# Running the first PEER expert blocks of both layers during routing: 8 in layer 0, 20 in layer 1

A Trainium2 kernel in raw Bass, reviewed for correctness before it was run.

## The reference

~~~python
import math
import jax, jax.numpy as jnp
from jax import lax
import numpy as np
D_MODEL = 1024
BATCH = 1
SEQ = 256
DEPTH = 2
N_ATTN_HEADS = 8
HEAD_DIM = 64
ATTN_WIDTH = N_ATTN_HEADS * HEAD_DIM
CONV_WIDTH = D_MODEL - ATTN_WIDTH
CONV_GROUPS = 8
MIX_WIDTH = ATTN_WIDTH + CONV_WIDTH
CONV_KERNEL = 31
IDX_HEADS = 8
IDX_DIM = 64
TOPK_KEYS = 256
ROPE_THETA = 500000.0
ROPE_DIM = HEAD_DIM // 4
Q_BLOCK = 128
PEER_HEADS = 8
PEER_KEYS = 128
PEER_EXPERTS = PEER_KEYS * PEER_KEYS
PEER_QDIM = 256
PEER_TOPK = 16
PEER_BLOCK = 128
NORM_EPS = 1e-6
IN_SIZES = (ATTN_WIDTH, ATTN_WIDTH, ATTN_WIDTH, IDX_HEADS * IDX_DIM, IDX_DIM, IDX_HEADS, 2 * CONV_WIDTH)
IN_COLS = 3 * ATTN_WIDTH + IDX_HEADS * IDX_DIM + IDX_DIM + IDX_HEADS + 2 * CONV_WIDTH
kernel_name = "hymba_dsa_conformer_peer_trunk"
F32 = jnp.float32
def rms_norm(x, gain=None, eps=NORM_EPS):
    xf = x.astype(F32)
    y = xf * lax.rsqrt(jnp.mean(xf * xf, axis=-1, keepdims=True) + eps)
    if gain is not None:
        y = y * gain.astype(F32)
    return y.astype(x.dtype)
def layer_norm(x, gain, bias, eps=NORM_EPS):
    xf = x.astype(F32)
    mu = jnp.mean(xf, axis=-1, keepdims=True)
    var = jnp.mean(jnp.square(xf - mu), axis=-1, keepdims=True)
    y = (xf - mu) * lax.rsqrt(var + eps) * gain.astype(F32) + bias.astype(F32)
    return y.astype(x.dtype)
def rope_tables(positions):
    inv_freq = jnp.power(jnp.float32(ROPE_THETA), -jnp.arange(0, ROPE_DIM, 2, dtype=F32) / ROPE_DIM)
    ang = positions.astype(F32)[..., None] * inv_freq
    return jnp.cos(ang)[:, :, None, :], jnp.sin(ang)[:, :, None, :]
def partial_rope(x, cos, sin):
    half = ROPE_DIM // 2
    x1, x2, xp = x[..., :half], x[..., half:ROPE_DIM], x[..., ROPE_DIM:]
    c = cos.astype(x.dtype)
    s = sin.astype(x.dtype)
    return jnp.concatenate([x1 * c - x2 * s, x2 * c + x1 * s, xp], axis=-1)
def split_offsets():
    return [int(v) for v in np.cumsum(np.array(IN_SIZES))[:-1]]
def dsa_attention(q, k, v, q_idx, k_idx, w_idx):
    B, T = q.shape[0], q.shape[1]
    n_sel = min(TOPK_KEYS, T // 4)
    nb = T // Q_BLOCK
    def to_blocks(a):
        return jnp.swapaxes(a.reshape((B, nb, Q_BLOCK) + a.shape[2:]), 0, 1)
    starts = jnp.arange(nb, dtype=jnp.int32) * Q_BLOCK
    kpos = jnp.arange(T, dtype=jnp.int32)
    idx_scale = IDX_DIM ** -0.5
    w_scale = IDX_HEADS ** -0.5
    attn_scale = HEAD_DIM ** -0.5
    k_idx_f = k_idx.astype(F32)
    def block(args):
        qb, qib, wb, start = args
        qpos = start + jnp.arange(Q_BLOCK, dtype=jnp.int32)
        causal = kpos[None, :] <= qpos[:, None]
        dots = jnp.einsum('bqhd,bkd->bqhk', qib.astype(F32), k_idx_f) * idx_scale
        score = jnp.einsum('bqh,bqhk->bqk', wb.astype(F32) * w_scale, jax.nn.relu(dots))
        score = jnp.where(causal[None], score, -jnp.inf)
        _, sel = lax.top_k(score, n_sel)
        valid = sel <= qpos[None, :, None]
        kg = jax.vmap(lambda kb, ib: kb[ib])(k, sel)
        vg = jax.vmap(lambda vb, ib: vb[ib])(v, sel)
        logits = jnp.einsum('bqhd,bqnhd->bhqn', qb.astype(F32), kg.astype(F32)) * attn_scale
        logits = jnp.where(valid[:, None], logits, -jnp.inf)
        p = jax.nn.softmax(logits, axis=-1)
        o = jnp.einsum('bhqn,bqnhd->bqhd', p, vg.astype(F32))
        return o.astype(q.dtype)
    out = lax.map(block, (to_blocks(q), to_blocks(q_idx), to_blocks(w_idx), starts))
    return jnp.swapaxes(out, 0, 1).reshape(B, T, N_ATTN_HEADS, HEAD_DIM)
def conformer_conv(u, w_dw, b_dw, ln_g, ln_b):
    a, g = jnp.split(u, 2, axis=-1)
    h = a * jax.nn.sigmoid(g)
    h = lax.conv_general_dilated(
        h, w_dw[:, None, :].astype(h.dtype), window_strides=(1,),
        padding=((CONV_KERNEL - 1, 0),), dimension_numbers=('NWC', 'WIO', 'NWC'),
        feature_group_count=CONV_WIDTH) + b_dw.astype(h.dtype)
    h = layer_norm(h, ln_g, ln_b)
    return jax.nn.silu(h)
def peer_ffn(h, w_q, sub_keys, exp_u, exp_v):
    B, T, D = h.shape
    nb = T // PEER_BLOCK
    half = PEER_QDIM // 2
    hb = jnp.swapaxes(h.reshape(B, nb, PEER_BLOCK, D), 0, 1)
    def block(xb):
        q = (xb @ w_q).reshape(B, PEER_BLOCK, PEER_HEADS, 2, half)
        s = jnp.einsum('bthpd,hpnd->bthpn', q.astype(F32), sub_keys.astype(F32))
        s1, i1 = lax.top_k(s[..., 0, :], PEER_TOPK)
        s2, i2 = lax.top_k(s[..., 1, :], PEER_TOPK)
        cand = (s1[..., :, None] + s2[..., None, :]).reshape(B, PEER_BLOCK, PEER_HEADS, PEER_TOPK * PEER_TOPK)
        cand_idx = (i1[..., :, None] * PEER_KEYS + i2[..., None, :]).reshape(B, PEER_BLOCK, PEER_HEADS, PEER_TOPK * PEER_TOPK)
        top_s, pos = lax.top_k(cand, PEER_TOPK)
        e = jnp.take_along_axis(cand_idx, pos, axis=-1)
        g = jax.nn.softmax(top_s, axis=-1)
        u = exp_u[e]
        act = jax.nn.gelu(jnp.einsum('btd,bthkd->bthk', xb.astype(F32), u.astype(F32)), approximate=False)
        coef = (g * act).astype(xb.dtype)
        vv = exp_v[e]
        return jnp.einsum('bthk,bthkd->btd', coef, vv)
    out = lax.map(block, hb)
    return jnp.swapaxes(out, 0, 1).reshape(B, T, D)
def setup_inputs(seed: int = 0) -> dict:
    key = jax.random.key(seed)
    ks = jax.random.split(key, 24)
    n = jax.random.normal
    L, D = DEPTH, D_MODEL
    x = n(ks[0], (BATCH, SEQ, D), F32)
    c = n(ks[1], (BATCH, D), F32)
    positions = jnp.broadcast_to(jnp.arange(SEQ, dtype=jnp.int32)[None, :], (BATCH, SEQ))
    w_ada = n(ks[2], (L, D, 6 * D), F32) * (0.5 * D ** -0.5)
    b_ada = n(ks[3], (L, 6 * D), F32) * 0.02
    w_in = n(ks[4], (L, D, IN_COLS), F32) * D ** -0.5
    q_norm_g = 1.0 + 0.02 * n(ks[5], (L, HEAD_DIM), F32)
    k_norm_g = 1.0 + 0.02 * n(ks[6], (L, HEAD_DIM), F32)
    idx_k_ln_g = 1.0 + 0.02 * n(ks[7], (L, IDX_DIM), F32)
    idx_k_ln_b = 0.02 * n(ks[8], (L, IDX_DIM), F32)
    conv_dw = n(ks[9], (L, CONV_KERNEL, CONV_WIDTH), F32) * CONV_KERNEL ** -0.5
    conv_b = 0.02 * n(ks[10], (L, CONV_WIDTH), F32)
    conv_ln_g = 1.0 + 0.02 * n(ks[11], (L, CONV_WIDTH), F32)
    conv_ln_b = 0.02 * n(ks[12], (L, CONV_WIDTH), F32)
    out_g_attn = 1.0 + 0.02 * n(ks[13], (L, ATTN_WIDTH), F32)
    out_g_conv = 1.0 + 0.02 * n(ks[14], (L, CONV_WIDTH), F32)
    w_out = n(ks[15], (L, MIX_WIDTH, D), F32) * MIX_WIDTH ** -0.5
    peer_wq = n(ks[16], (L, D, PEER_HEADS * PEER_QDIM), F32) * D ** -0.5
    peer_sub_keys = n(ks[17], (L, PEER_HEADS, 2, PEER_KEYS, PEER_QDIM // 2), F32) * (PEER_QDIM // 2) ** -0.5
    peer_u = n(ks[18], (L, PEER_EXPERTS, D), F32) * D ** -0.5
    peer_v = n(ks[19], (L, PEER_EXPERTS, D), F32) * PEER_HEADS ** -0.5
    return {"x": x, "c": c, "positions": positions, "w_ada": w_ada, "b_ada": b_ada,
            "w_in": w_in, "q_norm_g": q_norm_g, "k_norm_g": k_norm_g,
            "idx_k_ln_g": idx_k_ln_g, "idx_k_ln_b": idx_k_ln_b, "conv_dw": conv_dw,
            "conv_b": conv_b, "conv_ln_g": conv_ln_g, "conv_ln_b": conv_ln_b,
            "out_g_attn": out_g_attn, "out_g_conv": out_g_conv, "w_out": w_out,
            "peer_wq": peer_wq, "peer_sub_keys": peer_sub_keys, "peer_u": peer_u,
            "peer_v": peer_v}
def reference(x, c, positions, w_ada, b_ada, w_in, q_norm_g, k_norm_g, idx_k_ln_g,
              idx_k_ln_b, conv_dw, conv_b, conv_ln_g, conv_ln_b, out_g_attn, out_g_conv,
              w_out, peer_wq, peer_sub_keys, peer_u, peer_v):
    B, T, D = x.shape
    cos, sin = rope_tables(positions)
    c_act = jax.nn.silu(c)
    offs = split_offsets()
    for l in range(DEPTH):
        mod = (c_act @ w_ada[l] + b_ada[l])[:, None, :]
        sh1, sc1, g1, sh2, sc2, g2 = jnp.split(mod, 6, axis=-1)
        h = rms_norm(x) * (1.0 + sc1) + sh1
        proj = h @ w_in[l]
        q, k, v, qi, ki, wi, cu = jnp.split(proj, offs, axis=-1)
        q = partial_rope(rms_norm(q.reshape(B, T, N_ATTN_HEADS, HEAD_DIM), q_norm_g[l]), cos, sin)
        k = partial_rope(rms_norm(k.reshape(B, T, N_ATTN_HEADS, HEAD_DIM), k_norm_g[l]), cos, sin)
        v = v.reshape(B, T, N_ATTN_HEADS, HEAD_DIM)
        qi = partial_rope(qi.reshape(B, T, IDX_HEADS, IDX_DIM), cos, sin)
        ki = partial_rope(layer_norm(ki, idx_k_ln_g[l], idx_k_ln_b[l])[:, :, None, :], cos, sin)[:, :, 0, :]
        attn = dsa_attention(q, k, v, qi, ki, wi).reshape(B, T, ATTN_WIDTH)
        conv = conformer_conv(cu, conv_dw[l], conv_b[l], conv_ln_g[l], conv_ln_b[l])
        mixed = jnp.concatenate([rms_norm(attn, out_g_attn[l]), rms_norm(conv, out_g_conv[l])], axis=-1)
        x = x + g1 * (mixed @ w_out[l])
        h2 = rms_norm(x) * (1.0 + sc2) + sh2
        x = x + g2 * peer_ffn(h2, peer_wq[l], peer_sub_keys[l], peer_u[l], peer_v[l])
    return x
_drawn_inputs = setup_inputs
def setup_inputs(seed=0):
    import zlib
    import numpy as np
    out = dict(_drawn_inputs(seed))
    spreads = {}
    factors = {'q_norm_g': 6.37,
     'k_norm_g': 6.756,
     'idx_k_ln_g': 2.854,
     'idx_k_ln_b': 3.391,
     'conv_b': 3.435,
     'conv_ln_g': 4.477,
     'conv_ln_b': 4.922,
     'out_g_attn': 5.047,
     'out_g_conv': 4.95}
    for name, (base, spread) in spreads.items():
        noise = np.random.default_rng([zlib.crc32(name.encode()), seed]).standard_normal(out[name].shape)
        drawn = base * np.exp(spread * noise) if base else spread * noise
        out[name] = __import__('jax').numpy.asarray(drawn.astype(out[name].dtype))
    for name, factor in factors.items():
        out[name] = (out[name] * factor).astype(out[name].dtype)
    return out
~~~

## The kernel before

This version passed the check below.

Parts that the change does not touch are left out, as marked.

~~~python
from contextlib import ExitStack
import numpy as np
import concourse.bass as bass
from concourse import mybir
F32 = mybir.dt.float32
F32R = mybir.dt.float32r
BF16 = mybir.dt.bfloat16
I32 = mybir.dt.int32
U32 = mybir.dt.uint32
ALU = mybir.AluOpType
ACT = mybir.ActivationFunctionType
AX = mybir.AxisListType
P = 128
NORM_EPS = 1e-6
ROPE_THETA = 500000.0
PEER_TOPK = 16
NEG = -1.0e30
TAKEN = -3.0e38
RING = 7
WSLOTS = 3
class Chain:
    def __init__(self, eng, step_sem):
        self.eng, self.step_sem, self.count = eng, step_sem, {}
        self.i, self.per, self.start = None, {}, {}
    def lag(self, ins):
        self(ins, wait=False)
        if self.count[self.step_sem] > 1:
            self.eng.wait_ge(self.step_sem, self.count[self.step_sem] - 1)
    def settle(self):
        self.eng.wait_ge(self.step_sem, self.count[self.step_sem])
    def __call__(self, ins, sem=None, wait=True):
        s = self.step_sem if sem is None else sem
# ... lines 33 to 35 left out
        if wait:
            self.eng.wait_ge(s, n if self.i is None else n + self.i * self.per[s])
    def enter(self, i, per):
        self.i, self.per, self.start = i, per, dict(self.count)
# ... lines 40 to 44 left out
def plan(depth):
# ... lines 46 to 59 left out
    for l in range(depth):
# ... lines 61 to 65 left out
            for q in range(2):
                job("hT", l, t, q)
        block("cu1", l)
        job("cv", l, 2)
        job("cv", l, 3)
        block("cu0", l)
        job("cv", l, 0)
        job("cv", l, 1)
        for name in ("qi", "ki", "q", "k", "v"):
            block(name, l)
            for t in range(2):
                job(name, l, t)
        job("iT", l, 0)
        job("iT", l, 1)
        job("kiT", l)
        for n in range(6):
            job("dot", l, n)
        for t in range(2):
            for name in ("qT", "kT"):
                job(name, l, t)
        for t in range(2):
            job("cT", l, t)
        job("S", l, 0)
        for n in range(6):
            for m in LOGITS_AHEAD[n]:
                job("S", l, m)
            if l == 0:
                ada(ADA_ATTENTION[n])
            job("PT", l, n)
            if n == 3:
                block("out", l, 0)
                block("out", l, 1)
                out_tile(l, 0)
        out_tile(l, 1)
        for q in range(2):
            job("h2T", l, 0, q)
        block("sk", l)
        for n in range(4):
            job("skT", l, n)
        for q in range(2):
            job("h2T", l, 1, q)
        mid = ADA_MID if l == 0 else [[], [], [], []]
        for b in range(4):
            block("wq", l, b)
            job("qp", l, b, 0)
            job("qp", l, b, 1)
            ada(mid[b] if more or l else [])
            if b:
                job("s", l, b - 1, 0)
                job("s", l, b - 1, 1)
        job("s", l, 3, 0)
        job("s", l, 3, 1)
        if more:
            ada(ADA_TAIL)
        job("eT", l, 0)
        job("eT", l, 1)
    return seq
CAND_ROWS = [(0, 0, 1, 16), (16, 1, 3, 8), (40, 4, 4, 4), (56, 8, 8, 1)]
NCAND = 64
EARLY = (0, 16)
LOGITS_AHEAD = [[1], [2], [3], [4, 5], [], []]
ADA_ATTENTION = [[(0, 4), (0, 5)], [(0, 6), (0, 7)], [(0, 8)], [(0, 9)], [], []]
ADA_MID = [[(0, 10)], [(0, 11), (1, 0)], [(1, 1), (1, 2)], [(1, 3)]]
ADA_TAIL = [(1, b) for b in range(4, 12)]
def trunk(nc, x, c, positions, w_ada, b_ada, w_in, q_norm_g, k_norm_g, idx_k_ln_g, idx_k_ln_b,
          conv_dw, conv_b, conv_ln_g, conv_ln_b, out_g_attn, out_g_conv, w_out, peer_wq,
          peer_sub_keys, peer_u, peer_v, out):
    _, T, D = x.shape
    L = w_ada.shape[0]
    DH = q_norm_g.shape[1]
    TAPS, CW = conv_dw.shape[1:]
    AW = out_g_attn.shape[1]
    NH = AW // DH
    NI = NH
    ROT = DH // 4
    HALF = ROT // 2
    KT = D // P
    CT = CW // P
    HP = peer_sub_keys.shape[1]
    NK = peer_sub_keys.shape[3]
    SEL = min(256, T // 4)
    CU0 = 3 * AW + NI * DH + DH + NI
    assert (T, D, NH, DH, CW, NK, HP) == (256, 1024, 8, 64, 512, 128, 8) and L == 2
    seq = plan(L)
    blocks = [n for kind, n in seq if kind == "block"]
    jobs = [n for kind, n in seq if kind == "job"]
    job_at = {n: i for i, n in enumerate(jobs)}
    block_at = {n: i for i, n in enumerate(blocks)}
    last_job, cur = {}, None
    for kind, n in seq:
        if kind == "block":
            cur = n
        elif n[0] == "out":
            last_job[("out", n[1], n[2])] = n
        elif cur is not None and (n[0] == cur[0] or (cur[0][:2] == "cu" and n[0] == "cv")
                                  or (cur[0], n[0]) in (("sk", "skT"), ("wq", "qp"))):
            last_job[cur] = n
    scratch = nc.dram_tensor("mod_rows", [L, 6 * D], F32, kind="Internal").ap()
    with ExitStack() as ctx:
        def sb(name, shape, dt=F32):
            return ctx.enter_context(nc.sbuf_tensor(name, shape, dt))
        def sem(name):
            return ctx.enter_context(nc.semaphore(name))
        xs = sb("xs", [P, 2, D])
        h2hi = sb("h2hi", [P, KT, T], F32R)
        h2lo = sb("h2lo", [P, KT, T], F32R)
        u_raw = sb("u_raw", [P, 2, D])
        v_raw = sb("v_raw", [P, 2, D])
        uT_hi = sb("uT_hi", [P, KT, P], F32R)
        uT_lo = sb("uT_lo", [P, KT, P], F32R)
        v_hi = sb("v_hi", [P, 2, D], F32R)
        v_lo = sb("v_lo", [P, 2, D], F32R)
        c_hi = sb("c_hi", [P, 2, T], F32R)
        c_lo = sb("c_lo", [P, 2, T], F32R)
        gel = sb("gel", [P, 2, T])
        ident = sb("ident", [P, P])
        iota = sb("iota", [P, P])
        row_start = sb("row_start", [P, 16])
        tri = sb("tri", [P, P])
# ... lines 185 to 217 left out
        MODA = top[0]
# ... lines 219 to 230 left out
        PW = 34 * DH
# ... lines 232 to 242 left out
        HCW = TAPS - 1 + T
# ... lines 244 to 266 left out
        ps = ctx.enter_context(nc.psum_tensor("ps", [P, 8, 512], F32))
# ... lines 268 to 311 left out
        silu_done = sem("silu_done")
        mixed_ready = sem("mixed_ready")
        mixedT_ready = sem("mixedT_ready")
        xmid_ready = sem("xmid_ready")
        skT_ready = sem("skT_ready")
        h2_ready = sem("h2_ready")
        h2T_ready = sem("h2T_ready")
        qpT_ready = sem("qpT_ready")
        s_ready = sem("s_ready")
        gexp_in = sem("gexp_in")
        gexp_done = sem("gexp_done")
        sel_ready = sem("sel_ready")
        selT_ready = sem("selT_ready")
        hot_ready = sem("hot_ready")
        hot2_ready = sem("hot2_ready")
        hot2_cast = sem("hot2_cast")
        gated = sem("gated")
        gate_mm = sem("gate_mm")
        gate_stored = sem("gate_stored")
        gate_scaled = sem("gate_scaled")
        u_landed = [sem(f"u_landed{s}") for s in range(2)]
        v_landed = [sem(f"v_landed{s}") for s in range(2)]
        uT_turned = sem("uT_turned")
        uThi_done = sem("uThi_done")
        uTlo_done = sem("uTlo_done")
        uT_copied = sem("uT_copied")
        vhi_done = sem("vhi_done")
        vlo_done = sem("vlo_done")
        act_mm = sem("act_mm")
        gelu_done = sem("gelu_done")
        c_done = sem("c_done")
        y_mm = sem("y_mm")
        x_done = sem("x_done")
        out_stored = sem("out_stored")
        def bank(name):
            n = job_at[name]
            return n % RING, n // RING + 1
        def wait_full(eng, name):
            b, n = bank(name)
            eng.wait_ge(full[b], n)
            return ps[:, b, :]
        cand_start = [at + (a - a0) * nb for at, a0, na, nb in CAND_ROWS for a in range(a0, a0 + na)]
        mod_order = [(n[1], n[2]) for n in blocks if n[0] == "ada"]
        BT = 4
        NBATCH = T // BT
        NSTEP = NK
        def tile_steps(eng, chain, per, step, first, last):
            step(first, first)
            step(first + 1, first + 1)
            with eng.Fori(0, (last - first - 4) // 4) as i:
                if chain is not None:
                    chain.enter(i, per)
                for u in range(4):
                    step(i * 4 + (first + 2 + u), first + 2 + u)
                if chain is not None:
                    chain.leave((last - first - 4) // 4)
            step(last - 2, last - 2)
            step(last - 1, last - 1)
        def early_steps(eng, l, step):
            with eng.Fori(0, EARLY[l] // 4 - 1) as i:
                for u in range(4):
                    step(i * 4 + u, u)
            for k in range(EARLY[l] - 4, EARLY[l]):
                step(k, k)
        def brow(n):
            s = n % WSLOTS
            return v_raw[0:1, s // 2, (s % 2) * 512:(s % 2) * 512 + 512]
        def stage(m):
            return gel[:, m % 2, 0:P]
        def loads(l, j, k):
            if isinstance(j, int):
                return 16 * ((l * NSTEP + j) // 2 + 1)
            return (j - k % 2) * 8 + 16 * (l * NSTEP // 2 + 1)
        scaled_before = [NBATCH * sum(e > 0 for e in EARLY[:l]) for l in range(L)]
        early_before = [sum(EARLY[:l]) for l in range(L)]
        def early_uT(buf, k, q):
            return buf[:, k % 2, q * 512:q * 512 + 512]
        def hot_rows(k):
            raw = (u_raw, v_raw)[k % 4 // 2]
            return raw[:, k % 2, :].rearrange("p (r t i) -> p r t i", r=2, t=BT)
        def hot_picks(k):
            return (gel, bias)[k % 2].rearrange("p a t -> p (a t)").bitcast(BF16).rearrange(
                "p (r i t) -> p r i t", r=2, t=BT)
        def lagged_batches(eng, ahead, after, lag):
            for k in range(lag):
                ahead(k, k * BT, k)
            with eng.Fori(0, NBATCH // 8 - 1) as i:
                for k in range(8):
                    ahead(i * 8 + (k + lag), i * (8 * BT) + (k + lag) * BT, k + lag)
                    after(i * 8 + k, i * (8 * BT) + k * BT, k)
            for k in range(NBATCH - 8, NBATCH):
                if k + lag < NBATCH:
                    ahead(k + lag, (k + lag) * BT, k + lag)
                after(k, k * BT, k)
        def gate_batches(eng, batch):
            with eng.Fori(0, NBATCH // 8) as i:
                for k in range(8):
                    batch(i * 8 + k, i * (8 * BT) + k * BT, k)
        block_ctx = ctx.enter_context(nc.Block())
        @block_ctx.sync
        def _(sp):
            sp.dma_start(ccol[:, :], c[0, :].rearrange("(p k) -> p k", k=KT)).then_inc(c_landed, 16)
            sp.dma_start(xs[:, :, :], x[0].rearrange("(a p) d -> p a d", p=P)).then_inc(x_landed, 16)
            def load_block(n):
                name = blocks[n]
                slot = n % WSLOTS
                if n >= WSLOTS:
                    b, k = bank(last_job[blocks[n - WSLOTS]])
                    sp.wait_ge(full[b], k)
                w = wring[:, slot, :].rearrange("p (k n) -> p k n", k=KT)
                l = name[1]
                got = w_in_slot[slot]
                win = w_in[l].rearrange("(k p) n -> p k n", p=P)
                if name[0] == "ada":
                    src = w_ada[l].rearrange("(p k) n -> p k n", k=KT)[:, :, name[2] * 512:name[2] * 512 + 512]
                    sp.dma_start(w, src).then_inc(got, 16)
                    sp.dma_start(brow(n), b_ada[l:l + 1, name[2] * 512:name[2] * 512 + 512]).then_inc(got, 16)
                    return
                if name[0] in ("q", "k", "v", "qi"):
                    a = {"q": 0, "k": 1, "v": 2, "qi": 3}[name[0]] * AW
                    pieces = [(w, win[:, :, a:a + 512])]
# ... lines 433 to 448 left out
            for l in range(L):
                while n < len(blocks) and (blocks[n][1] == l or blocks[n][0] == "ada"):
                    if l and n == block_at[("cu1", l)]:
                        sp.wait_ge(c_done, l * NSTEP)
                    load_block(n)
                    n += 1
                def load_u(j, k):
                    if l or k >= 2:
                        sp.wait_ge(uT_turned, (j + l * NSTEP) * 2 - 2)
                    sp.dma_start(u_raw[:, k % 2, :],
                                 peer_u[l, bass.ds(j * P, P), :]).then_inc(u_landed[k % 2], 16)
                def load_v(j, k):
                    if l or k >= 2:
                        sp.wait_ge(vlo_done, j + (l * NSTEP - 1))
                    sp.dma_start(v_raw[:, k % 2, :],
                                 peer_v[l, bass.ds(j * P, P), :]).then_inc(v_landed[k % 2], 16)
                def load_experts(j, k):
                    if k != early or not early:
                        load_u(j, k)
                    load_v(j, k)
                early = EARLY[l]
                if early:
                    early_steps(sp, l, load_u)
# ... lines 472 to 480 left out
        def _(pool):
# ... lines 482 to 513 left out
            for l in range(L):
# ... lines 515 to 559 left out
                def early_lo(j, k):
                    jj = j + l * NSTEP
                    for q in range(2):
                        pool.wait_ge(uT_copied, j * 2 + (2 * early_before[l] + q + 1))
                        pool.tensor_tensor(early_uT(v_lo, k, q), early_uT(v_raw, k, q),
                                           early_uT(v_hi, k, q).bitcast(F32),
                                           ALU.subtract).then_inc(uTlo_done, 1)
                if EARLY[l]:
                    early_steps(pool, l, early_lo)
                if l == 0:
# ... lines 570 to 581 left out
        def _(pe):
# ... lines 583 to 631 left out
            for l in range(L):
# ... lines 633 to 691 left out
                def values(n):
                    t, heads, nk = DOTS[n]
                    pe.wait_ge(ptT_ready, 6 * l + n + 1)
                    if heads[0] == 0 and (l or t):
                        pe.wait_ge(pv_free, 2 * l + t)
                    for i, h in enumerate(heads):
# ... lines 698 to 723 left out
                            ada(*a)
                    pe.wait_ge(exp_ready, 6 * l + n + 1)
                    turn4(("PT", l, n), [ex[:, n % 2, i * P:(i + 1) * P] for i in range(4)])
                    if n == 3:
                        for blk in range(2):
                            w_out_blocks.append(use_block("out", l, blk))
                        out_tile(0)
                values(5)
                out_tile(1)
                turn_h2(0)
                use_block("sk", l)
                raw = wring[:, block_at[("sk", l)] % WSLOTS, 0:16 * NK].rearrange("p (g n) -> p g n", g=16)
                for n in range(4):
                    turn4(("skT", l, n), [raw[:, 4 * n + i, :] for i in range(4)])
                turn_h2(1)
                pe.wait_ge(h2T_ready, 4 * (l + 1))
                pe.wait_ge(skT_ready, 4 * (l + 1))
                def subkeys(blk):
                    pe.wait_ge(qpT_ready, 2 * (4 * l + blk + 1))
                    for t in range(2):
                        b, o = open_job("s", l, blk, t)
                        for i in range(4):
                            g = 4 * blk + i
                            ins = pe.matmul(o[:, i * NK:(i + 1) * NK], qpT[:, g, t * P:(t + 1) * P], skT[:, g, :],
                                            start=True, stop=True)
                        ins.then_inc(full[b], 1)
                for blk in range(4):
                    w = use_block("wq", l, blk)
                    for s in range(2):
                        b, o = open_job("qp", l, blk, s)
                        for i in range(2):
                            col = (2 * s + i) * P
                            ins = mm_all(o[:, i * T:(i + 1) * T],
                                         [(w[:, k, col:col + P], hT[:, k, :]) for k in range(KT)])
                        ins.then_inc(full[b], 1)
                    if l == 0:
                        for a in ADA_MID[blk]:
                            ada(*a)
                    if blk:
                        subkeys(blk - 1)
                subkeys(3)
                if l == 0:
                    for a in ADA_TAIL:
                        ada(*a)
                if EARLY[l]:
                    def ring_consumed(name):
                        for m in jobs[:job_at[name] + 1][-RING:]:
                            b, n = bank(m)
                            pe.wait_ge(free[b], n)
                    def early_turn(j, k):
                        pe.wait_ge(u_landed[k % 2], loads(l, j, k))
                        for q in range(2):
                            for i in range(4):
                                d = 4 * q + i
                                ins = pe.transpose(ps[:, 2 * (k % 2) + q, i * P:(i + 1) * P],
                                                   u_raw[:, k % 2, d * P:(d + 1) * P], ident[:, :])
                            ins.then_inc(uT_turned, 1)
                    def early_activations(j, k):
                        jj = j + l * NSTEP
                        pe.wait_ge(gelu_done, jj - 1)
                        o = ps[:, 4 + k % 2, 0:T]
                        for q in range(2):
                            pe.wait_ge(uTlo_done, jj * 2 + (q + 1))
                            hi = early_uT(v_hi, k, q).rearrange("p (d e) -> p d e", e=P)
                            lo = early_uT(v_lo, k, q).rearrange("p (d e) -> p d e", e=P)
                            for i in range(4):
                                d = 4 * q + i
                                pe.matmul(o, hi[:, i], h2hi[:, d, :], start=d == 0, stop=False)
                                pe.matmul(o, hi[:, i], h2lo[:, d, :], start=False, stop=False)
                                ins = pe.matmul(o, lo[:, i], h2hi[:, d, :], start=False, stop=d == KT - 1)
                        ins.then_inc(act_mm, 1)
                    ring_consumed(("s", l, 3, 1))
                    pe.wait_ge(h2lo_done, 4 * (l + 1))
                    early_turn(0, 0)
                    early_turn(1, 1)
                    def early_step(j, k):
                        early_activations(j, k)
                        if k < EARLY[l] - 2:
                            early_turn(j + 2, k + 2)
                    early_steps(pe, l, early_step)
                    pe.wait_ge(gelu_done, l * NSTEP + EARLY[l])
                for t in range(2):
                    pe.wait_ge(sel_ready, 2 * l + t + 1)
                    b, o = open_job("eT", l, t)
                    for i in range(3):
                        ins = pe.transpose(o[:, i * P:(i + 1) * P], seln[:, t, i, :, :].rearrange("p h k -> p (h k)"),
                                           ident[:, :])
                    ins.then_inc(full[b], 1)
                last_jobs = jobs[:job_at[("eT", l, 1)] + 1][-RING:]
                for name in last_jobs:
                    b, n = bank(name)
                    pe.wait_ge(free[b], n)
                if l == 0:
                    pe.sem_inc(gate_mm, 4)
                def gate_batch(n, t0, k):
                    pe.wait_ge(gated, n + (l * NBATCH + 3))
                    pe.wait_ge(hot2_cast, n + (l * NBATCH + 3))
                    pe.wait_ge(gate_stored, n + (l * NBATCH + 1))
                    if EARLY[l]:
                        pe.wait_ge(gate_scaled, n + (scaled_before[l] + 1))
                    hot = hot_rows(k)
                    for t in range(BT):
                        ins = pe.matmul(ps[:, k % 4, t * P:(t + 1) * P], hot[:, 1, t, :], hot[:, 0, t, :],
                                        start=True, stop=True)
                    ins.then_inc(gate_mm, 1)
                gate_batches(pe, gate_batch)
                def turn(j, k):
                    pe.wait_ge(u_landed[k % 2], loads(l, j, k))
                    for q in range(2):
                        for i in range(4):
                            d = 4 * q + i
                            ins = pe.transpose(ps[:, q, i * P:(i + 1) * P], u_raw[:, k % 2, d * P:(d + 1) * P],
                                               ident[:, :])
                        ins.then_inc(uT_turned, 1)
                def activations(j, k):
                    jj = j + l * NSTEP
                    pe.wait_ge(uThi_done, jj * 2 + 2)
                    pe.wait_ge(uTlo_done, jj * 2 + 2)
                    o = ps[:, 2 + k % 2, 0:T]
                    for d in range(KT):
# ... lines 844 to 847 left out
                def outputs(j, k):
                    jj = j + l * NSTEP
                    pe.wait_ge(c_done, jj + 1)
                    pe.wait_ge(vlo_done, jj + 1)
                    s = k % 2
                    for t in range(2):
                        for q in range(2):
# ... lines 855 to 858 left out
                            ins = pe.matmul(o, c_lo[:, s, ts], v_hi[:, s, qs], start=False, stop=k == NSTEP - 1)
                    ins.then_inc(y_mm, 1)
                pe.wait_ge(h2lo_done, 4 * (l + 1))
                pe.wait_ge(gate_stored, NBATCH * (l + 1) + 4)
                early = EARLY[l]
                if early:
                    pe.wait_ge(gate_scaled, scaled_before[l] + NBATCH + 4)
                turn(early, early)
                def step(j, k):
                    activations(j, k)
                    if k < NSTEP - 1:
# ... lines 870 to 875 left out
                if early:
                    tile_steps(pe, None, None, early_outputs, 0, early)
                tile_steps(pe, None, None, step, early, NSTEP)
                outputs(NSTEP - 1, NSTEP - 1)
            assert done[0] == len(seq)
        @block_ctx.scalar
        def _(act):
# ... lines 883 to 908 left out
            for l in range(L):
# ... lines 910 to 955 left out
                for t in range(2):
                    act.wait_ge(silu_in, 2 * l + t + 1)
                    act.activation(hb[:, t, AW:D], hb[:, t, AW:D], ACT.Silu).then_inc(silu_done, 1)
                def take_mixed(t):
                    for q in range(2):
                        evac(("mT", l, t, q), hT[:, 4 * q:4 * q + 4, t * P:(t + 1) * P], mixedT_ready, src=four)
                def take_h2(t):
                    for q in range(2):
                        o = wait_full(act, ("h2T", l, t, q))
                        act.copy(h2hi[:, 4 * q:4 * q + 4, t * P:(t + 1) * P], four(o)).then_inc(act_hi, 1)
                        act.wait_ge(act_hi, 4 * l + 2 * t + q + 1)
                        evac(("h2T", l, t, q), hT[:, 4 * q:4 * q + 4, t * P:(t + 1) * P], h2T_ready, src=four)
                for n in range(6):
                    t, heads, nk = DOTS[n]
                    act.wait_ge(logits_ready, 6 * l + n + 1)
                    if n >= 2:
                        wait_full(act, ("PT", l, n - 2))
                    for i, h in enumerate(heads):
                        ins = act.activation(ex[:, n % 2, i * nk:(i + 1) * nk], lg[:, n % 2, i * nk:(i + 1) * nk],
                                             ACT.Exp, bias=negm[:, n % 2, i:i + 1], scale=float(DH) ** -0.5,
                                             accum_out=rsum[:, t, h:h + 1])
                        seq_(ins, sem=exp_part, wait=h == heads[-1])
                    act.sem_inc(exp_ready, 1)
                    if l == 0:
                        for a in ADA_ATTENTION[n]:
                            ada(*a)
                    if n >= 2:
                        act.wait_ge(pv_full, 6 * l + n - 1)
                    evac(("PT", l, n), pt[:, n % 2, :], ptT_ready)
                    if n == 3:
                        take_mixed(0)
                take_mixed(1)
                take_h2(0)
                for n in range(4):
                    evac(("skT", l, n), skT[:, 4 * n:4 * n + 4, :].rearrange("p g n -> p (g n)"), skT_ready)
                take_h2(1)
                def scores(blk):
                    for t in range(2):
                        evac(("s", l, blk, t), sc[:, t, 4 * blk:4 * blk + 4, :].rearrange("p g n -> p (g n)"), s_ready)
                for blk in range(4):
                    for s in range(2):
                        g = 4 * blk + 2 * s
                        evac(("qp", l, blk, s), qpT[:, g:g + 2, :].rearrange("p g t -> p (g t)"), qpT_ready)
                    if l == 0:
                        for a in ADA_MID[blk]:
                            ada(*a)
                    if blk:
                        scores(blk - 1)
                scores(3)
                if l == 0:
                    for a in ADA_TAIL:
                        ada(*a)
                if EARLY[l]:
                    def early_split(j, k):
                        for q in range(2):
                            act.wait_ge(uT_turned, (j + l * NSTEP) * 2 + (q + 1))
                            src = ps[:, 2 * (k % 2) + q, :]
                            act.copy(early_uT(v_hi, k, q), src).then_inc(uThi_done, 1)
                            act.copy(early_uT(v_raw, k, q), src).then_inc(uT_copied, 1)
                    act.wait_ge(y_mm, l * NSTEP)
                    early_split(0, 0)
                    early_split(1, 1)
                    def early_step(j, k):
                        act.wait_ge(act_mm, j + (l * NSTEP + 1))
                        row = gates[:, j, :] if isinstance(j, int) else \
                            gates[:, bass.ds(j, 1), :].rearrange("p a t -> p (a t)")
                        act.activation(row, ps[:, 4 + k % 2, 0:T], ACT.Gelu).then_inc(gelu_done, 1)
                        if k < EARLY[l] - 2:
                            early_split(j + 2, k + 2)
                    early_steps(act, l, early_step)
                for t in range(2):
                    act.wait_ge(gexp_in, 2 * l + t + 1)
                    g = seln[:, t, 2, :, :].rearrange("p h k -> p (h k)")
                    act.activation(g, g, ACT.Exp).then_inc(gexp_done, 1)
                    o = wait_full(act, ("eT", l, t))
                    seq_(act.copy(gateT[:, t * P:(t + 1) * P], o[:, 2 * P:3 * P]), wait=False)
                    evac(("eT", l, t), pickT[:, :, t * P:(t + 1) * P], selT_ready,
                         src=lambda o: o[:, 0:2 * P].rearrange("p (a t) -> p a t", a=2))
                seq_.settle()
                if l == 0:
                    act.sem_inc(gate_stored, 4)
                    act.sem_inc(hot2_cast, 2)
                def hot2_batch(n, t0, k):
                    act.wait_ge(hot2_ready, n + (l * NBATCH + 1))
                    act.wait_ge(gate_mm, n + (l * NBATCH + 1))
                    act.copy(hot_rows(k)[:, 1], hot_picks(k)[:, 1].rearrange("p i t -> p t i")).then_inc(hot2_cast, 1)
                def gate_batch(n, t0, k):
                    act.wait_ge(gate_mm, n + (l * NBATCH + 5))
                    src = ps[:, k % 4, :].rearrange("p (t i) -> p t i", i=P)[:, :, EARLY[l]:P]
                    act.copy(gates[:, EARLY[l]:P, bass.ds(t0, BT)].rearrange("p i t -> p t i"),
                             src).then_inc(gate_stored, 1)
                lagged_batches(act, hot2_batch, gate_batch, 2)
                def split_uT(j, k):
                    jj = j + l * NSTEP
                    for q in range(2):
                        act.wait_ge(uT_turned, jj * 2 + (q + 1))
                        act.copy(uT_hi[:, 4 * q:4 * q + 4, :].rearrange("p k e -> p (k e)"),
                                 ps[:, q, :]).then_inc(uThi_done, 1)
                split_uT(EARLY[l], EARLY[l])
                def split_v(j, k):
                    act.wait_ge(v_landed[k % 2], loads(l, j, k))
                    if l or k >= 2:
                        act.wait_ge(y_mm, j + (l * NSTEP - 1))
                    act.copy(v_hi[:, k % 2, :], v_raw[:, k % 2, :]).then_inc(vhi_done, 1)
                def step(j, k):
                    jj = j + l * NSTEP
                    split_v(j, k)
                    act.wait_ge(act_mm, jj + 1)
                    if k < NSTEP - 1:
                        split_uT(j + 1, k + 1)
                    if l or k >= 2:
                        act.wait_ge(c_done, jj - 1)
                    act.activation(gel[:, k % 2, :], ps[:, 2 + k % 2, 0:T], ACT.Gelu).then_inc(gelu_done, 1)
                if l == 0:
                    for i in range(2):
                        act.wait_ge(mod_stored[i], 16 * (len(mod_order) // 2))
                if EARLY[l]:
                    tile_steps(act, None, None, split_v, 0, EARLY[l])
                tile_steps(act, None, None, step, EARLY[l], NSTEP)
        @block_ctx.vector
        def _(dve):
# ... lines 1077 to 1096 left out
            MAGIC = 1.5 * 2.0 ** 23
# ... lines 1098 to 1177 left out
            for l in range(L):
# ... lines 1179 to 1391 left out
                def scale_batch(n, t0, k):
                    dve.wait_ge(gate_stored, n + (l * NBATCH + 5))
                    a = gates[:, 0:EARLY[l], bass.ds(t0, BT)].rearrange("p i t -> p t i")
                    g = ps[:, k % 4, :].rearrange("p (t i) -> p t i", i=P)[:, :, 0:EARLY[l]]
                    tt(a, a, g, ALU.mult).then_inc(gate_scaled, 1)
                if EARLY[l]:
                    if not scaled_before[l]:
                        dve.sem_inc(gate_scaled, 4)
                    dve.wait_ge(gelu_done, l * NSTEP + EARLY[l])
                    lagged_batches(dve, hot_batch, scale_batch, 4)
                    dve.wait_ge(gate_scaled, scaled_before[l] + NBATCH + 4)
                else:
                    gate_batches(dve, hot_batch)
                def split_uT(j, k):
                    jj = j + l * NSTEP
                    for q in range(2):
                        dve.wait_ge(uThi_done, jj * 2 + (q + 1))
                        hi = uT_hi[:, 4 * q:4 * q + 4, :].rearrange("p k e -> p (k e)")
                        lo = uT_lo[:, 4 * q:4 * q + 4, :].rearrange("p k e -> p (k e)")
                        tt(lo, ps[:, q, :], hi.bitcast(F32), ALU.subtract).then_inc(uTlo_done, 1)
                split_uT(EARLY[l], EARLY[l])
                def split_v(j, k):
                    s = k % 2
# ... lines 1415 to 1419 left out
                def early_step(j, k):
# ... lines 1421 to 1423 left out
                    tt(c_lo[:, s, :], gate_row(j), c_hi[:, s, :].bitcast(F32), ALU.subtract).then_inc(c_done, 1)
                def step(j, k):
                    jj = j + l * NSTEP
                    s = k % 2
                    split_v(j, k)
                    if k < NSTEP - 1:
                        split_uT(j + 1, k + 1)
                    dve.wait_ge(gelu_done, jj + 1)
                    seq_(tt(gel[:, s, :], gel[:, s, :], gate_row(j), ALU.mult))
                    seq_(dve.tensor_copy(c_hi[:, s, :], gel[:, s, :]))
                    tt(c_lo[:, s, :], gel[:, s, :], c_hi[:, s, :].bitcast(F32), ALU.subtract).then_inc(c_done, 1)
                if EARLY[l]:
                    tile_steps(dve, seq_, {dve_step: 4}, early_step, 0, EARLY[l])
                tile_steps(dve, seq_, {dve_step: 8}, step, EARLY[l], NSTEP)
                dve.wait_ge(y_mm, NSTEP * (l + 1))
                dve.wait_ge(gate_landed, 32 * (l + 1))
                for t in range(2):
# ... lines 1441 to 1445 left out
CONV_ORDER = (2, 3, 0, 1)
POOL_TAPS = (19, 24)
DOTS = [(0, (0, 2, 4, 6), 128), (0, (1, 3, 5, 7), 128),
        (1, (0, 2), 256), (1, (4, 6), 256), (1, (1, 3), 256), (1, (5, 7), 256)]
_INS = ["x", "c", "positions", "w_ada", "b_ada", "w_in", "q_norm_g", "k_norm_g", "idx_k_ln_g",
        "idx_k_ln_b", "conv_dw", "conv_b", "conv_ln_g", "conv_ln_b", "out_g_attn", "out_g_conv",
        "w_out", "peer_wq", "peer_sub_keys", "peer_u", "peer_v"]
def kernel(**inputs):
    import concourse.bacc as bacc
    from concourse.bass_utils import run_bass_kernel_spmd
    nc = bacc.Bacc("TRN2", target_bir_lowering=False, num_devices=1)
    arrays, args = {}, {}
    for name in _INS:
        a = np.ascontiguousarray(inputs[name])
        arrays[f"in_{name}"] = a
        args[name] = nc.dram_tensor(f"in_{name}", a.shape, mybir.dt.from_np(a.dtype), kind="ExternalInput").ap()
    o = nc.dram_tensor("out_x", inputs["x"].shape, F32, kind="ExternalOutput").ap()
# ... lines 1463 to 1466 left out
~~~

## The change

While the vector engine does the top-k routing, the tensor, scalar and GpSimd engines would otherwise idle. The kernel therefore computes the GELU activations of the first expert blocks ahead of the gates and scales them once the gates exist. The change gives layer 0 eight such blocks, where it had none, and raises layer 1 from 16 to 20. `early_steps` peels its first four steps so that the first-use waits of layer 0 can be dropped statically.

~~~diff
--- before.py
+++ after.py
@@ -121,9 +121,9 @@
         job("eT", l, 1)
     return seq
 CAND_ROWS = [(0, 0, 1, 16), (16, 1, 3, 8), (40, 4, 4, 4), (56, 8, 8, 1)]
 NCAND = 64
-EARLY = (0, 16)
+EARLY = (8, 20)
 LOGITS_AHEAD = [[1], [2], [3], [4, 5], [], []]
 ADA_ATTENTION = [[(0, 4), (0, 5)], [(0, 6), (0, 7)], [(0, 8)], [(0, 9)], [], []]
 ADA_MID = [[(0, 10)], [(0, 11), (1, 0)], [(1, 1), (1, 2)], [(1, 3)]]
 ADA_TAIL = [(1, b) for b in range(4, 12)]
@@ -367,11 +367,14 @@
                     chain.leave((last - first - 4) // 4)
             step(last - 2, last - 2)
             step(last - 1, last - 1)
         def early_steps(eng, l, step):
-            with eng.Fori(0, EARLY[l] // 4 - 1) as i:
-                for u in range(4):
-                    step(i * 4 + u, u)
+            for k in range(4):
+                step(k, k)
+            if EARLY[l] > 8:
+                with eng.Fori(0, EARLY[l] // 4 - 2) as i:
+                    for u in range(4):
+                        step(i * 4 + (4 + u), 4 + u)
             for k in range(EARLY[l] - 4, EARLY[l]):
                 step(k, k)
         def brow(n):
             s = n % WSLOTS
@@ -779,9 +782,10 @@
                                                    u_raw[:, k % 2, d * P:(d + 1) * P], ident[:, :])
                             ins.then_inc(uT_turned, 1)
                     def early_activations(j, k):
                         jj = j + l * NSTEP
-                        pe.wait_ge(gelu_done, jj - 1)
+                        if l or k >= 2:
+                            pe.wait_ge(gelu_done, jj - 1)
                         o = ps[:, 4 + k % 2, 0:T]
                         for q in range(2):
                             pe.wait_ge(uTlo_done, jj * 2 + (q + 1))
                             hi = early_uT(v_hi, k, q).rearrange("p (d e) -> p d e", e=P)
@@ -1011,9 +1015,10 @@
                             act.wait_ge(uT_turned, (j + l * NSTEP) * 2 + (q + 1))
                             src = ps[:, 2 * (k % 2) + q, :]
                             act.copy(early_uT(v_hi, k, q), src).then_inc(uThi_done, 1)
                             act.copy(early_uT(v_raw, k, q), src).then_inc(uT_copied, 1)
-                    act.wait_ge(y_mm, l * NSTEP)
+                    if l:
+                        act.wait_ge(y_mm, l * NSTEP)
                     early_split(0, 0)
                     early_split(1, 1)
                     def early_step(j, k):
                         act.wait_ge(act_mm, j + (l * NSTEP + 1))
~~~

## The check

The check is the build for the chip, then a run in the instruction-level simulator with its race detector on. The run must end, and the outputs must be finite and agree with the reference within bounds. The ways it can end:

A. it passes
B. a data race: two accesses to the same memory (SBUF, PSUM or DRAM) that nothing orders, a PSUM bank conflict among them
C. a semaphore race: a wait that different increments can meet, or an increment or clear that is not ordered with a wait and can change what the wait sees
D. deadlock or hang: instructions wait on each other for ever, whether the build finds the cycle, the simulator stops, or the run times out
E. NaN or inf turns up in an output or on the way
F. wrong values: finite, but they differ from the reference by more than the check allows
G. a read of memory that was never written or still holds another tile's data, or an access out of bounds
H. the build refuses the kernel: no space, an operand or instruction that the hardware rules do not allow, or a check of the builder such as low-precision accumulation
I. the chip stops the program with an error

## The review, before the run

**Trip counts.** `early_steps` now runs steps 0..3, then `Fori(0, EARLY[l] // 4 - 2)`, then the last four. For 8 that is 0..3 and 4..7 with no loop. For 20 it is 0..3, three trips covering 4..15, and 16..19. `tile_steps` gives 2+4+2 = 8 and 2+16+2 = 20 early steps. The remainders are 120 = 4+29·4 and 108 = 4+26·4. The `Chain` increments per trip (4 and 8) still match. Safe.

**Gate semaphores.** `scaled_before` becomes [0, 64], so the credit of 4 on `gate_scaled` is given once, in layer 0. PE waits for n+1 in layer 0 and n+65 in layer 1. Each value means that batch n-4 has been scaled: 4+(n-3) and 68+(n-3). Safe.

**Early counters.**
- `early_before` is [0, 8], so Pool's `uT_copied` wait is right in both layers.
- `load_u` waits for `2j-2` turns from k = 2 on, which frees the same half of `u_raw`.
- The new `if l or k >= 2` on `gelu_done` and `if l` on `y_mm` drop only waits whose value would be zero or negative.

**Early buffers.**
- PE reuses banks 0–3 for step j+2 only after `uTlo_done` of step j. Pool posts that after ACT's `uT_copied`.
- Banks 4 and 5 are guarded by `gelu_done`, and on first use by the `uTlo_done` chain, which starts after ACT's tail work.
- `v_raw` holds the bias rows (`brow`). SP reuses those slots on `full` alone, so PE appears to be their reader. ACT overwrites `v_raw` only after `uT_turned`, which follows PE's ada jobs. Safe.

**PSUM hand-over from the ring in layer 0.** This deserves the least trust. The ring has seven banks, and PE clears it before the early transposes with `ring_consumed(("s", l, 3, 1))`. That call waits on `free` for the seven jobs ending at `("s", l, 3, 1)`.

In layer 1 this is the last ring job before `eT`. In layer 0 it is not. `plan` runs `if more: ada(ADA_TAIL)` after it, and PE issues those eight jobs, (1,4) to (1,11), just before the `if EARLY[l]` block. Before the change `EARLY[0]` was 0, so the block ran only in layer 1.

Number the tail jobs J..J+7. `open_job` for J+7 needs J's bank to be free, so job J is known to be drained. Jobs J+1..J+7 are seven consecutive jobs and fill all seven banks. `ring_consumed` names only jobs below J, whose banks have already been reopened. Its waits are satisfied and say nothing about the tail.

PE then waits for `h2lo_done`, an h2 counter, and for `u_landed`. In layer 0 SP issues the first two u loads with no wait, after its weight loads. Those loads wait only on `full`, which PE itself posts. None of these carries ACT's reads of the tail results.

`early_turn(0, 0)` therefore writes `ps[:, 0]` and `ps[:, 1]`, and `early_turn(1, 1)` writes banks 2 and 3. Nothing orders these writes after ACT has drained the ada rows there. The first PE wait that depends on ACT past its tail is `uTlo_done` in `early_activations`, after both turns.

The Trainium skill's PSUM page says that a TensorE write concurrent with another engine's read of one bank and quadrant is a collision. It also says that colliding reads mostly return wrong data. Even without an overlap in time, the two accesses have no happens-before edge, which a race detector reports. The wait should name the last `ADA_TAIL` job in layer 0.

**Gates rows.** SBUF arithmetic suggests that `gates` (128 KiB per partition) shares space with phase buffers whose layout is not shown. Rows 16–19 in layer 1 are newly written early. They are a second possible conflict that the visible lines cannot close.

**Other failures.** No cycle of waits was found: layer 0 follows the protocol layer 1 already used. The formulas and dtypes are unchanged.

Chances: A 9%, B 79%, C 3%, D 3%, E 1%, F 3%, G 1%, H 1%, I 0%.

Forecast: B

## The result

The version failed with a data race.

~~~text
PsumBankConflict: PSUM bank conflict (core 0): PE WRITE(ps) and the earlier Activation READ(ps) both use PSUM bank 0, partitions 0-31, and nothing orders them: the earlier instruction is Activation instruction #133 and engine PE is only synchronized with Activation instructions through #125. Two engines may not access one 2048-byte PSUM bank within the same 32-partition quadrant at the same time, reads included and whether or not their bytes overlap (here partitions 0-127 on Activation and 0-127 on PE): the bank is one single-ported RAM per partition and the hardware does not arbitrate. On trn2 the NEFF runs to completion and NRT reports TRAINIUM_NC_ERROR_TYPE_PSUM_COLLISION (NRT_EXEC_COMPLETED_WITH_ERR, code 1004), a colliding read can return corrupted data and a colliding Activation or DVE write is mostly dropped; measured for every pairing of a PE write, an Activation read or write and a DVE read or write in one block, clean across quadrants and across banks. Order the two with a semaphore wait, or put them on different banks. (neuron-cc's scheduler fences such pairs, in a pass concourse does not run; Tile serializes the accesses to each PSUM bank.)
Prior Instruction I-6108 : ACT TensorCopy wait:S[mod_stored0]>=160 out=[dt.float32@gel_set:[[512, 128], [1, 128]]] in=[dt.float32@ps_set:[[4096, 128], [1, 128]]]  update:S[bank0_free]++1
Current Instruction I-2889 :  PE Matmult wait:S[u_landed0]>=16 out=[dt.float32@ps_set:[[4096, 128], [1, 128]]] in=[dt.float32@ident_set:[[128, 128], [1, 128]], dt.float32@u_raw_set:[[2048, 128], [1, 128]]] start_tensor_calc=True stop_tensor_calc=True is_transpose=True tile_size=(128, 128) tile_position=(0, 0) 
~~~

## The repair

A later version passed the same check. Against the failing version:

~~~diff
--- before.py
+++ after.py
@@ -790,19 +790,19 @@
                             pe.wait_ge(uTlo_done, jj * 2 + (q + 1))
                             hi = early_uT(v_hi, k, q).rearrange("p (d e) -> p d e", e=P)
                             lo = early_uT(v_lo, k, q).rearrange("p (d e) -> p d e", e=P)
                             for i in range(4):
                                 d = 4 * q + i
                                 pe.matmul(o, hi[:, i], h2hi[:, d, :], start=d == 0, stop=False)
                                 pe.matmul(o, hi[:, i], h2lo[:, d, :], start=False, stop=False)
                                 ins = pe.matmul(o, lo[:, i], h2hi[:, d, :], start=False, stop=d == KT - 1)
                         ins.then_inc(act_mm, 1)
-                    ring_consumed(("s", l, 3, 1))
+                    ring_consumed(jobs[job_at[("eT", l, 0)] - 1])
                     pe.wait_ge(h2lo_done, 4 * (l + 1))
                     early_turn(0, 0)
                     early_turn(1, 1)
                     def early_step(j, k):
                         early_activations(j, k)
                         if k < EARLY[l] - 2:
                             early_turn(j + 2, k + 2)
                     early_steps(pe, l, early_step)
                     pe.wait_ge(gelu_done, l * NSTEP + EARLY[l])
~~~

## Why

**The fault.** `EARLY = (8, 20)` makes PE enter the `if EARLY[l]` block in layer 0, which it never did with `EARLY[0]` at 0. That block hands the PSUM ring over to the early transposes with `ring_consumed(("s", l, 3, 1))`. The name is right for layer 1 and out of date for layer 0, where `plan` puts `ada(ADA_TAIL)` between the last `s` job and `eT`.

**What the wait covers.** `ring_consumed(name)` takes `jobs[:job_at[name] + 1][-RING:]` and waits for `free` on each of these seven jobs. Let J be the first tail job. The wait names J-7..J-1. The tail has eight jobs, J..J+7, and `bank` gives job n the bank `n % RING`. Jobs J..J+6 have therefore already reopened all seven banks, and these waits are met before PE reaches them. Opening J+7 tells PE that J has been drained. Jobs J+1..J+7 occupy all seven banks, and PE knows nothing of their drains.

**The order of events.** PE issues the last tail matmuls, passes `ring_consumed`, then `h2lo_done`, then `u_landed`. None of these waits follows ACT's copies of J+1..J+7. `early_turn(0, 0)` then transposes into `ps[:, 0]`.

The reported PE instruction fits. It is a transpose from `u_raw` that waits for `u_landed0` at 16, and `loads(0, 0, 0)` is 16.

The reported ACT instruction fits too. It copies 128 columns on 128 partitions from `ps` into `gel`, which matches `stage(m)`, and it posts `bank0_free`. ACT's later wait on `mod_stored`, `16 * (len(mod_order) // 2)`, implies twelve stores per parity if all 24 mod blocks are staged. A copy that needs 160, ten earlier stores on its parity, is then the eleventh of that parity, index 20 of 24. The tail is the last eight, 16 to 23. ACT's ada code is left out, so the index is an inference. So is the reading that ACT #125 is the drain of J.

Banks 1 to 3 have the same gap in `early_turn(0, 0)` and `early_turn(1, 1)`. The checker stopped at bank 0. The first PE wait that reaches past ACT's tail is `uTlo_done` in `early_activations`, after both turns.

**The repair.** `ring_consumed(jobs[job_at[("eT", l, 0)] - 1])` names whichever job precedes `eT`. In layer 0 this is the last tail job, so the seven waits cover J+1..J+7, and J was already known. In layer 1, where the code runs no tail, it is still `("s", 1, 3, 1)`, so nothing changes there.

This cures the fault: PE now waits for ACT's `free` increments, which the drains themselves post. ACT runs its tail before its own early block, so the wait does not depend on the early transposes.

The repair leaves the rest of the change alone: the new `EARLY`, the peeled `early_steps`, and the dropped `gelu_done` and `y_mm` waits. That version passed, so none of those lines had to be undone: the new `EARLY` exposed the outdated name, and the other two played no part in the failure. The pass also gives no sign of trouble from the extra early rows of `gates`.

**Not settled.** The run does not show the exact job numbers, nor whether the accesses would overlap in time on hardware.

## On a chip

Yes, if the timing lets the two meet: the Trainium skill's PSUM page says that a TensorE write against a ScalarE read of one bank and quadrant raises a collision error (status 1004) and that the colliding read mostly returns wrong data, which here would be the layer 1 modulation rows. By the code, a transpose that lands wholly before the copy would also replace those rows with expert data. Whether the timing on a chip brings this about was not run.

## The review in hindsight

The review named the cause, the engines, the banks and the repair, and chose the right letter. The deciding step was to take the literal name in `ring_consumed(("s", l, 3, 1))` and check it against `plan` for layer 0, then count: eight tail jobs against seven banks means that the named waits are already satisfied and that of the tail only J is known to be drained. It then checked that neither `h2lo_done` nor `u_landed` carries ACT's tail reads.

The second suspicion, `gates` rows 16 to 19 in layer 1, was left open because the layout is not shown. The repaired version keeps those rows early and passed, so it was not a fault the check finds.

## What to carry to other kernels

When a setting switches on a guarded block for a layer or trip that never ran it, recheck every job or semaphore value that the block names as a constant, against the schedule of that trip. A hand-over of a ring must wait for the last job in each bank that the new user writes, in every variant. Derive these jobs from the job order, as the repair does, and count how many jobs come after the named one: each later job leaves its own drain uncovered, and in a ring like this one, with as many later jobs as banks, the wait adds no order. Under the bank and quadrant rule of PSUM, a read that drains a bank needs a wait before another engine writes that bank.
